# A change to a kernel

A Trainium2 kernel in raw Bass. Each change is traced through the code before it is run; then its result is given, and at the end why.

## The inputs

From the reference program:

~~~python
D_MODEL = 1024
BATCH = 1
SEQ = 2048
DEPTH = 1
CHUNK = 64
N_META = 16
HEAD_DIM = 64
A_HEADS = 8
A_KV_HEADS = 2
A_WINDOW = 128
A_WINDOW_CHUNKS = A_WINDOW // CHUNK
B_HEADS = 8
B_KV_RANK = 128
IDX_HEADS = 8
IDX_DIM = 64
TOPK_MAX = 256
B_Q_BLOCK = 64
D_FF = -(-8 * D_MODEL // (3 * 256)) * 256
DEEPNORM_ALPHA = (2 * DEPTH) ** 0.25
DEEPNORM_BETA = (8 * DEPTH) ** -0.25
A_Q = A_HEADS * HEAD_DIM
A_KV = A_KV_HEADS * HEAD_DIM
B_Q = B_HEADS * HEAD_DIM
IN_COLS = (A_Q, A_KV, A_KV, B_Q, B_KV_RANK, IDX_HEADS * IDX_DIM, IDX_DIM, IDX_HEADS, 2 * D_MODEL)
IN_WIDTH = sum(IN_COLS)
kernel_name = "hybrid_swa_sink_dsa_gated_deepnorm"
_drawn_inputs = setup_inputs
def setup_inputs(seed: int = 0) -> dict:
    key = jax.random.key(seed)
    ks = jax.random.split(key, 24)
    def nrm(k, shape, scale):
        return jax.random.normal(k, shape, jnp.float32) * scale
    beta = DEEPNORM_BETA
    return {
        "x": nrm(ks[0], (BATCH, SEQ, D_MODEL), 1.0),
        "meta_tokens": nrm(ks[1], (N_META, D_MODEL), 1.0),
        "ln0_g": 1.0 + nrm(ks[2], (D_MODEL,), 0.02),
        "ln0_b": nrm(ks[3], (D_MODEL,), 0.02),
        "w_in": nrm(ks[4], (DEPTH, D_MODEL, IN_WIDTH), D_MODEL ** -0.5),
        "b_gate": nrm(ks[5], (DEPTH, 2 * D_MODEL), 0.02),
        "kv_norm_g": 1.0 + nrm(ks[6], (DEPTH, B_KV_RANK), 0.02),
        "w_uk": nrm(ks[7], (DEPTH, B_HEADS, B_KV_RANK, HEAD_DIM), B_KV_RANK ** -0.5),
        "w_uv": nrm(ks[8], (DEPTH, B_HEADS, B_KV_RANK, HEAD_DIM), B_KV_RANK ** -0.5),
        "k_idx_g": 1.0 + nrm(ks[9], (DEPTH, IDX_DIM), 0.02),
        "k_idx_b": nrm(ks[10], (DEPTH, IDX_DIM), 0.02),
        "sinks": nrm(ks[11], (DEPTH, A_HEADS), 0.5),
        "w_o_a": nrm(ks[12], (DEPTH, A_Q, D_MODEL), A_Q ** -0.5 * beta),
        "w_o_b": nrm(ks[13], (DEPTH, B_Q, D_MODEL), B_Q ** -0.5 * beta),
        "w_out": nrm(ks[14], (DEPTH, D_MODEL, D_MODEL), D_MODEL ** -0.5 * beta),
        "ln1_g": 1.0 + nrm(ks[15], (DEPTH, D_MODEL), 0.02),
        "ln1_b": nrm(ks[16], (DEPTH, D_MODEL), 0.02),
        "w_ff_gate": nrm(ks[17], (DEPTH, D_MODEL, D_FF), D_MODEL ** -0.5),
        "w_ff_up": nrm(ks[18], (DEPTH, D_MODEL, D_FF), D_MODEL ** -0.5),
        "w_ff_down": nrm(ks[19], (DEPTH, D_FF, D_MODEL), D_FF ** -0.5 * beta),
        "ln2_g": 1.0 + nrm(ks[20], (DEPTH, D_MODEL), 0.02),
        "ln2_b": nrm(ks[21], (DEPTH, D_MODEL), 0.02),
    }
def setup_inputs(seed=0):
    import zlib
    import numpy as np
    out = dict(_drawn_inputs(seed))
    spreads = {}
    factors = {'meta_tokens': 8.0,
     'b_gate': 8.0,
     'kv_norm_g': 8.0,
     'k_idx_g': 5.134,
     'k_idx_b': 6.364,
     'sinks': 8.0,
     'ln1_g': 2.748,
     'ln1_b': 2.729,
     'ln2_g': 2.953,
     'ln2_b': 2.749}
    for name, (base, spread) in spreads.items():
        noise = np.random.default_rng([zlib.crc32(name.encode()), seed]).standard_normal(out[name].shape)
        drawn = base * np.exp(spread * noise) if base else spread * noise
        out[name] = __import__('jax').numpy.asarray(drawn.astype(out[name].dtype))
    for name, factor in factors.items():
        out[name] = (out[name] * factor).astype(out[name].dtype)
    return out
~~~

## The kernel

This version passes the check below. Parts that the changes do not touch are left out, as marked.

~~~python
from contextlib import ExitStack
import concourse.bass as bass
from concourse import mybir
ALU = mybir.AluOpType
ACT = mybir.ActivationFunctionType
AX = mybir.AxisListType.X
F32 = mybir.dt.float32
F32R = mybir.dt.float32r
I32 = mybir.dt.int32
BF16 = mybir.dt.bfloat16
P = 128
D = 1024
KT = D // P
SEQ = 2048
META = 16
L = SEQ + META
CHUNK = 64
HEADS = 8
# ... lines 19 to 27 left out
LP = L + PAD
# ... lines 29 to 34 left out
WIN = 2 * CHUNK + CHUNK
WA = META + WIN
TINY, TOP = 2.0 ** -126, 3e38
MANTISSA = 23
EXPONENTS = [64, 32, 16, 8, 4, 2, 1]
ROUNDS = len(EXPONENTS) + 1 + MANTISSA
TILES = SEQ // P
STEPS = TILES * HEADS
# ... lines 43 to 50 stand in the diff
OWN_SEARCHES = 3
PRODUCTS = ["A11", "A12", "S2", "S1", "S3", "A22", "S4"]
DOWN = ["A11", "A12", "S2", "S1", "S3", "S4", "A22"]
CELL, NPASS, RING, LEAD = 4 * GROUP, 2, 4, 3
def f32(ap):
    return ap.bitcast(F32)
class Scope(ExitStack):
    def __init__(self, nc, tag):
        super().__init__()
        self.nc, self.tag, self.all_sems = nc, tag, []
    def sb(self, name, shape, dt=F32):
        return self.enter_context(self.nc.sbuf_tensor(f"{self.tag}_{name}", shape, dt))
    def ps(self, name, shape):
        return self.enter_context(self.nc.psum_tensor(f"{self.tag}_{name}", shape, F32))
    def sem(self, name):
        self.all_sems.append(self.enter_context(self.nc.semaphore(f"{self.tag}_{name}")))
        return self.all_sems[-1]
    def sems(self, name, n=2):
        return [self.sem(f"{name}{i}") for i in range(n)]
# ... lines 70 to 78 left out
def width(t):
    return META + P * (t + 1)
# ... lines 81 to 89 left out
def piece_steps():
    def columns(n):
        m, (t, h), q = n + IDX_AHEAD, divmod(n, HEADS), (n + HEADS) // (2 * HEADS)
        index = width(m // HEADS) + 200 if 0 <= m < STEPS else 0
        tally = 2 * width(2 * q + 2) + 3200 if 0 <= q < LATE - 1 else 0
        chosen = [1, 2, 1, 2, 1, 1, 1, 0][h] * width(t + 1) if 0 < t < 2 * LATE - 1 else 0
# ... lines 96 to 114 left out
UNITS, LOADS = unit_order()
LAST_OF_LOAD = {k: max(u for u, x in enumerate(UNITS) if x[2] == k) for k in range(len(LOADS))}
LAST_OF_GROUP = {g: max(u for u, x in enumerate(UNITS) if x[1] == g) for g in range(NG)}
PIECE_STEPS = piece_steps()
def pieces_in(n):
    return [divmod(p, KT) for p in PIECE_STEPS.get(n, [])]
def units_in(n):
# ... lines 122 to 128 stand in the diff
        ident = s.sb("ident", [P, P])
        raw = [s.sb(f"raw{u}", [P, KT, P]) for u in range(2)]
        first_hi, first_lo = s.sb("first_hi", [P, KT, P], F32R), s.sb("first_lo", [P, KT, P], F32R)
        id_ready = s.sem("id_ready")
        first_loaded = s.sems("first_loaded")
        of_units = (s.sems("w_loaded"), s.sem("hi_ready"), s.sem("lo_ready"), s.sem("acc_ready"), s.sem("acc_copied"), s.sems("stored", 3), s.sems("h_loaded"),
                    s.sem("g_loaded"), s.sem("key_loaded"), s.sem("nat_ready"), s.sem("square_ready"), s.sem("var_ready"), s.sem("rstd_ready"),
# ... lines 136 to 142 stand in the diff
        with Scope(nc, "ln") as a:
            xt = [a.sb(f"x{u}", [P, D]) for u in range(2)]
            spare = [late_score[1][:, c // 2, c % 2 * D:c % 2 * D + D] for c in range(4)] + [late_score[0][:, c, 0:D] for c in range(2)]
            raws = [t[:, :, :] for t in raw] + [t.rearrange("p (k c) -> p k c", k=KT) for t in spare]
            hm_hi, hm_lo = a.sb("hm_hi", [P, KT, META], F32R), a.sb("hm_lo", [P, KT, META], F32R)
            held_hi = [a.sb(f"held_hi{c}", [P, KT, P], F32R) for c in range(len(FIRST_CHUNKS))]
            held_lo = [a.sb(f"held_lo{c}", [P, KT, P], F32R) for c in range(len(FIRST_CHUNKS))]
# ... lines 150 to 156 left out
            part = [late_score[0][:, c, D:D + GROUP] for c in range(2)] + [wuk_t[:, :, :].rearrange("p j c -> p (j c)")]
# ... lines 158 to 161 left out
            x_loaded, w_loaded = a.sems("x_loaded"), a.sems("w_loaded", len(FIRST_CHUNKS))
            var_ready, rstd_ready, centered, scaled, h_ready = a.sem("var_ready"), a.sem("rstd_ready"), a.sem("centered"), a.sem("scaled"), a.sem("h_ready")
            h_stored = a.sems("h_stored", 3)
# ... lines 165 to 167 left out
            part_stored, kept_stored = a.sems("part_stored", 3), a.sems("kept_stored")
            next_hi_ready, next_lo_ready = of_units[1], of_units[2]
            TOKENS = [(META + P * i, P, P * i) for i in range(TILES)] + [(0, META, None)]
# ... lines 171 to 174 left out
            def split_of(tiles, meta, i):
                return tiles[i // TPG % 2][:, :, i % TPG * P:i % TPG * P + P] if i < TILES else meta[:, :, :]
            def sums_behind(i):
                return [2 * (i - TPG), 2 * (i - TPG) + 1] if TPG <= i < TILES else []
# ... lines 179 to 184 left out
            with nc.Block() as block:
                @block.sync
                def _(sp):
                    def load(i):
# ... lines 189 to 191 left out
                        sp.dma_start(xt[i % 2][0:n, :], meta_tokens if r is None else x[0, r:r + P, :]).then_inc(x_loaded[i % 2], 16)
                    def store(i):
                        col, n, r = TOKENS[i]
                        sp.wait_ge(h_ready, i + 1)
                        sp.dma_start(h0[col:col + n, :], hb[i % 3][0:n, :]).then_inc(h_stored[i % 3], 16)
                    def store_sum(k):
# ... lines 198 to 200 left out
                        sp.dma_start(proj[row:row + P, col:col + width_of(g)], part[k % 3][:, 0:width_of(g)]).then_inc(part_stored[k % 3], 16)
                    def keep(g):
                        sp.wait_ge(lo_ready, ready_at(g))
                        sp.dma_start(h_kept[g, 0], f32(h_hi[g][:, :, :]).rearrange("p k c -> p (k c)")).then_inc(kept_stored[g], 16)
                        sp.dma_start(h_kept[g, 1], f32(h_lo[g][:, :, :]).rearrange("p k c -> p (k c)")).then_inc(kept_stored[g], 16)
                    load(0)
                    sp.dma_start(gain[:, :], ln0_g.rearrange("(a d) -> a d", a=1).to_broadcast([P, D])).then_inc(gb_loaded, 16)
                    load(1)
                    sp.dma_start(shift[:, :], ln0_b.rearrange("(a d) -> a d", a=1).to_broadcast([P, D])).then_inc(gb_loaded, 16)
                    sp.wait_ge(zero_ready, 1)
                    sp.dma_start(proj[R_KA:R_KA + P, 0:PAD], zeros[:, 0:PAD]).then_inc(zero_stored, 16)
                    for half_cols in range(2):
                        sp.dma_start(v_nat[0:PAD, half_cols * 64:half_cols * 64 + 64], zeros[0:PAD, 0:PAD]).then_inc(zero_stored, 16)
# ... lines 214 to 367 left out
            done_with = a.all_sems
        with Scope(nc, "se") as a:
# ... lines 370 to 384 left out
            w_idx = a.sb("w_idx", [P, TILES, HEADS])
            query_key = a.sb("query_key", [P, L])
            dist = a.sb("dist", [P, L])
            score = late_score
            ints = score[1][:, 0, :].bitcast(I32)
# ... lines 390 to 397 left out
            above, left = a.sb("above", [P, 2]), a.sb("left", [P, 2])
            powers, steps = a.sb("powers", [P, MANTISSA]), a.sb("steps", [P, 2, MANTISSA])
            eights = a.sb("eights", [P, 3, 8])
            half = a.sb("half", [P, 2])
            acc = [a.ps(f"acc{u}", [P, GROUP]) for u in range(2)]
            nat, back = a.ps("nat", [P, 512]), a.ps("back", [P, 512])
            big_i = [a.ps(f"big_i{u}", [P, 1024]) for u in range(2)]
# ... lines 405 to 411 stand in the diff
                many = 1 if width(t) < 400 else max(2, len(blocks(t)))
                size = -(-width(t) // many // META) * META
                return [(a, min(size, width(t) - a)) for a in range(0, width(t), size)]
            idx_at = {item: i for i, item in enumerate((m, b) for m in range(STEPS) for b in range(len(cuts(m // HEADS))))}
            def index_blocks(m):
                return len(cuts(m // HEADS)) if 0 <= m < STEPS else 0
            def handed(q):
                return max(0, q - 1 - OWN_SEARCHES)
            def search_a(n, half):
                q, at = divmod(n + HEADS, 2 * HEADS)
                return (q + 1, 2 * at - 1 + half) if 0 <= q < LATE - 1 else (None, None)
            def search_b(n, half):
                q, at = divmod(n, 2 * HEADS)
                return (q + 1, 2 * at - 1 + half) if 0 <= q < LATE - 1 else (None, None)
            def selected(n):
                t, h = divmod(n, HEADS)
                return (t + 1, h) if 0 < t < 2 * LATE - 1 else (None, None)
            def score_of(t):
                return score[t // 2 % 2][:, t % 2, 0:width(t)]
            def one(tile, c):
                return tile[:, c:c + 1]
            def measured(n):
                if n < HEADS:
                    return {-15: 0, -10: 1}.get(n)
                return n // HEADS + 1 if n % HEADS == 6 and n // HEADS + 1 < 2 * LATE else None
            def flat(tile):
                return tile[:, :, :].rearrange("p k c -> p (k c)")
            with nc.Block() as block:
                @block.sync
                def _(sp):
                    sp.dma_start(wi_all, proj[R_WI:R_WI + HEADS, PAD + META:LP]).then_inc(wi_loaded, 16)
                    sp.dma_start(wuk.rearrange("r (h d) -> r h d", h=HEADS), w_uk[0].rearrange("h r d -> r h d")).then_inc(wi_loaded, 16)
                    sp.dma_start(bias_rows[:, :], b_gate[0].rearrange("(c p) -> c p", p=P)).then_inc(wi_loaded, 16)
                    sp.dma_start(cg[:, :], kv_norm_g.to_broadcast([P, P])).then_inc(g_loaded, 16)
                    sp.dma_start(kg[:, :], k_idx_g.to_broadcast([P, DH])).then_inc(g_loaded, 16)
                    sp.dma_start(kb[:, :], k_idx_b.to_broadcast([P, DH])).then_inc(g_loaded, 16)
                    def load_keys(j):
# ... lines 449 to 451 left out
                        for dst, r, rows in ((cin, R_CB, P), (kin, R_KI, DH), (vin, R_VA, P)):
                            sp.dma_start(dst[0:rows, 0:n], proj[r:r + rows, first + PAD:first + PAD + n]).then_inc(key_loaded, 16)
# ... lines 454 to 456 left out
                    def load_group(g):
                        sp.wait_ge(acc_ready, LAST_OF_GROUP[g + 2] + 1)
                        sp.dma_start(f32(flat(h_hi[g])), h_kept[g, 0]).then_inc(h_loaded[g], 16)
                        sp.dma_start(f32(flat(h_lo[g])), h_kept[g, 1]).then_inc(h_loaded[g], 16)
                    def load_qi(t):
# ... lines 462 to 464 left out
                        for half in range(2):
                            sp.dma_start(qi[half * DH:half * DH + DH, :, :],
                                         proj[R_QI:R_QI + 512, cols].rearrange("(h d) c -> d h c", d=DH)).then_inc(qi_loaded, 16)
                    def store_row(u):
# ... lines 469 to 471 left out
                        sp.dma_start(proj[chunk * P:chunk * P + P, col:col + GROUP], row[u % 3][:, :]).then_inc(stored[u % 3], 16)
# ... lines 473 to 477 left out
                    def store_natural(j):
                        first, n = KEY_TILES[j]
                        sp.wait_ge(square_ready, j + 1)
                        sp.dma_start(v_nat[first + PAD:first + PAD + n, :], vn[0:n, :]).then_inc(v_stored, 16)
                        sp.wait_ge(norm_ready, j + 1)
                        sp.dma_start(c_nat_kept[first:first + n, :], cn[j % 2][0:n, :]).then_inc(n_stored[j % 2], 16)
                    def store_distances(t):
                        sp.wait_ge(dist_ready, t + 1)
                        sp.dma_start(dist_kept[t, :, 0:width(t)], dist[:, 0:width(t)]).then_inc(dist_stored, 16)
# ... lines 487 to 490 left out
                    for n in range(FIRST_STEP, LAST_STEP + 1):
                        m = n + IDX_AHEAD
                        for u in units_in(n):
# ... lines 494 to 499 left out
                                store_row(u - 1)
                            if u < NK:
                                store_natural(u)
                            if 3 <= u < NK + 3:
                                store_keys(u - 3)
                            for r in range(2):
                                if u == LAST_OF_GROUP[r + 2]:
# ... lines 507 to 512 stand in the diff
                        if measured(n - 1) is not None:
                            store_distances(measured(n - 1))
                    store_row(len(UNITS) - 1)
                    for v in range(3):
                        sp.wait_ge(stored[v], 16 * len(range(v, len(UNITS), 3)))
                    sp.wait_ge(v_stored, 16 * NK)
                    for u in range(2):
                        sp.wait_ge(n_stored[u], 16 * len(range(u, NK, 2)))
                        sp.wait_ge(c_stored[u], 32 * len(range(u, NK, 2)))
                    sp.wait_ge(dist_stored, 16 * 2 * LATE)
                @block.gpsimd
                def _(pool):
# ... lines 525 to 551 left out
                    def orient(q, c):
# ... lines 553 to 565 left out
                        pool.sem_inc(sign_ready[c], 1)
                        pool.sem_inc(cand_ready[c], 1)
                    def judge(q, c, r):
# ... lines 569 to 571 left out
                        if r < len(EXPONENTS):
# ... lines 573 to 575 left out
                            pool.tensor_scalar(one(cand, c), one(step, c), down, one(cand, c), ALU.add, ALU.mult).then_inc(cand_ready[c], 1)
                        elif r == len(EXPONENTS):
# ... lines 578 to 586 left out
                            pool.tensor_tensor(one(cand, c), one(cand, c), steps[:, c, 0:1], ALU.add).then_inc(cand_ready[c], 1)
# ... lines 588 to 593 left out
                        else:
# ... lines 595 to 597 left out
                            if i < MANTISSA - 1:
                                pool.tensor_tensor(one(cand, c), one(base, c), one(step, c), ALU.add).then_inc(cand_ready[c], 1)
# ... lines 600 to 605 left out
                    def settle_a(q):
# ... lines 607 to 609 left out
                        pool.sem_inc(kth_ready[0], 1)
                    def settle_first(q):
# ... lines 612 to 614 left out
                        pool.tensor_tensor(fix_cand[:, :], one(kth, 1), steps[:, 1, MANTISSA - 1:MANTISSA], ALU.subtract).then_inc(fix_ready, 1)
# ... lines 616 to 618 left out
                    def settle_second(q):
                        pool.wait_ge(fix_counted, q)
# ... lines 621 to 624 left out
                        pool.tensor_tensor(one(kth, 1), one(kth, 1), one(sign, 1), ALU.mult).then_inc(kth_ready[1], 1)
# ... lines 626 to 634 left out
                    def part_b(n, half):
                        q, r = search_b(n, half)
                        if n > 0 and n % (2 * HEADS) == 0 and half == 0 and n // (2 * HEADS) < LATE:
# ... lines 638 to 646 left out
                    for n in range(FIRST_STEP, LAST_STEP + 1):
# ... lines 648 to 659 left out
                        if m >= 0 and m % HEADS == 4 and m // HEADS + 1 < TILES:
                            low_index(m // HEADS + 1)
                @block.tensor
                def _(pe):
# ... lines 664 to 713 left out
                    def turn_constants():
# ... lines 715 to 717 left out
                        for t in range(TILES):
# ... lines 719 to 734 left out
                def _(act):
# ... lines 736 to 778 left out
                    def orient(q):
                        t = 2 * q + 1
                        act.wait_ge(idx_done, t + 1)
                        if q > 1:
                            act.wait_ge(fix_ready, q - 1)
                        act.activation(junk_s[:, 0:width(t)], score_of(t), ACT.Sign, accum_out=one(count, 1)).then_inc(count_ready[1], 1)
                    def flip(q):
                        t = 2 * q + 1
                        act.wait_ge(sign_ready[1], q)
                        act.activation(score_of(t), score_of(t), ACT.Identity, scale=one(sign, 1))
                        act.drain()
                    def tally(q, r):
                        t, i = 2 * q + 1, r - len(EXPONENTS) - 1
                        if i <= 0:
                            act.wait_ge(cand_ready[1], (len(EXPONENTS) + 2) * (q - 1) + r + 1)
# ... lines 794 to 810 left out
                    act.activation(w_idx[:, :, :], back[:, 0:TILES * HEADS].rearrange("p (t h) -> p t h", h=HEADS), ACT.Copy,
# ... lines 812 to 814 left out
                    for j in range(HEADS // 2):
                        act.activation(wuk_t[:, j, :], nat[:, j * P:j * P + P], ACT.Copy, scale=neg_scale[:, j:j + 1])
# ... lines 817 to 819 left out
                    for n in range(FIRST_STEP, LAST_STEP + 1):
# ... lines 821 to 838 left out
                        if m >= 0 and m % HEADS == 3 and m // HEADS + 1 < TILES:
# ... lines 840 to 843 left out
                def _(dve):
# ... lines 845 to 868 left out
                    def low_keys(j):
                        first, n = KEY_TILES[j]
                        dve.wait_ge(key_hi, j + 1)
                        dve.tensor_tensor(cl[j % 2][:, 0:n], back[:, 0:n], f32(ch[j % 2][:, 0:n]), ALU.subtract)
                        dve.tensor_tensor(ki_lo[:, first:first + n], back[:, P:P + n], f32(ki_hi[:, first:first + n]), ALU.subtract).then_inc(key_lo, 1)
                    def sum_index(m, b):
                        t, h = divmod(m, HEADS)
# ... lines 876 to 881 stand in the diff
                        else:
                            dve.scalar_tensor_tensor(out=out, in0=rel[i % RELS][:, 0:wb], scalar=w_idx[:, t, h:h + 1], in1=out,
                                                     op0=ALU.mult, op1=ALU.add).then_inc(rel_free, 1)
                        dve.drain()
                    def hide(t):
                        dve.memset(score_of(t)[0:DH, width(t) - CHUNK:width(t)], -BIG)
                        dve.drain()
                        dve.sem_inc(idx_done, 1)
                    def orient(q):
                        if handed(q):
                            dve.wait_ge(kth_ready[0], handed(q))
                        dve.tensor_scalar(junk_v[:, 0:width(2 * q)], score_of(2 * q), 0.0, None, ALU.is_ge, ALU.add, accum_out=one(count, 0)).then_inc(count_ready[0], 1)
                    def flip(q):
                        dve.wait_ge(sign_ready[0], q)
# ... lines 896 to 927 left out
                    def tally(q, r):
                        t, own = 2 * q, q <= OWN_SEARCHES
                        if not own or r == 0:
                            dve.wait_ge(cand_ready[0], q + (ROUNDS - 1) * handed(q) + r)
# ... lines 932 to 938 left out
                    def tally_fix(q):
                        t = 2 * q + 1
                        dve.wait_ge(fix_ready, q)
                        dve.tensor_scalar(greater[:, 0:width(t)], score_of(t), fix_cand[:, :], None, ALU.is_ge, ALU.add,
                                          accum_out=fix_count[:, :]).then_inc(fix_counted, 1)
                    def restore(t):
                        c, x = t % 2, score_of(t)
                        if c:
                            dve.wait_ge(kth_ready[1], t // 2)
                        elif t // 2 > OWN_SEARCHES:
                            dve.wait_ge(kth_ready[0], handed(t // 2) + 1)
# ... lines 950 to 1015 left out
                    def distances(t):
                        w = width(t)
                        if t:
                            dve.wait_ge(dist_stored, 16 * t)
# ... lines 1020 to 1025 left out
                        dve.sem_inc(dist_ready, 1)
# ... lines 1027 to 1043 left out
                    for n in range(FIRST_STEP, LAST_STEP + 1):
# ... lines 1045 to 1060 left out
                        for b in range(index_blocks(m))[1:]:
                            sum_index(m, b)
                        if index_blocks(m) and m % HEADS == HEADS - 1:
                            hide(m // HEADS)
                        if t:
                            select(t, at, 1)
                        if n == -15:
                            first_pair()
# ... lines 1069 to 1075 stand in the diff
        c_nat = s.sb("c_nat", [P, 17 * P])
        wuv = s.sb("wuv", [P, HEADS, DH])
        qa, qb = s.sb("qa", [P, HEADS // 2, P]), s.sb("qb", [P, HEADS // 2, P])
        v_win = s.sb("v_win", [WH, 2, P])
        ql_hi, ql_lo = [s.sb(f"ql_hi{u}", [P, HEADS, P], F32R) for u in range(2)], [s.sb(f"ql_lo{u}", [P, HEADS, P], F32R) for u in range(2)]
        p_t = [s.sb(f"p_t{u}", [P, 4, P]) for u in range(PT)]
        ctx_t = s.sb("ctx_t", [P, HEADS, P])
        o_nat = [s.sb(f"o_nat{b}", [P, HEADS * DH]) for b in range(2)]
# ... lines 1084 to 1100 left out
        greater, equal = s.sb("greater", [P, L], BF16), s.sb("equal", [P, L], BF16)
        junk_v, junk_s = s.sb("junk_v", [P, L], BF16), s.sb("junk_s", [P, L], BF16)
        undo = s.sb("undo", [P, 4])
        count, wanted, sign = s.sb("count", [P, 2]), s.sb("wanted", [P, 2]), s.sb("sign", [P, 2])
        step, base, cand = s.sb("step", [P, 2]), s.sb("base", [P, 2]), s.sb("cand", [P, 2])
        kth, fix_count, fix_cand = s.sb("kth", [P, 4]), s.sb("fix_count", [P, 1]), s.sb("fix_cand", [P, 1])
        limit, verdict = s.sb("limit", [P, 1]), s.sb("verdict", [P, 1])
# ... lines 1108 to 1113 stand in the diff
        id_ready, const_ready, w_loaded, c_loaded = s.sem("id_ready"), s.sem("const_ready"), s.sem("w_loaded"), s.sems("c_loaded")
        iota_ready, iota_used = s.sem("iota_ready"), s.sem("iota_used")
        qa_loaded, qb_loaded, v_loaded, dist_loaded = s.sem("qa_loaded"), s.sem("qb_loaded"), s.sem("v_loaded"), s.sems("dist_loaded")
        q_scaled = s.sem("q_scaled")
        count_ready, sign_ready, cand_ready, kth_ready = s.sems("count_ready"), s.sems("sign_ready"), s.sems("cand_ready"), s.sems("kth_ready")
        fix_ready, fix_counted = s.sem("fix_ready"), s.sem("fix_counted")
        log_ready, log_free, u_ready, p_ready = s.sem("log_ready"), s.sem("log_free"), s.sem("u_ready"), s.sem("p_ready")
        turn_ready, turn_free, pt_free = s.sems("turn_ready"), s.sems("turn_free"), s.sems("pt_free", PT)
# ... lines 1122 to 1127 stand in the diff
            return [keys_of[a:a + 4] for a in range(0, len(keys_of), 4)]
        def transposed_in(n):
            t, h = divmod(n, HEADS)
            latents = [("latent", n, f) for f in range(len(fours(t)))]
            cut = (len(latents) + 1) // 2
            first, second = latents[:cut], latents[cut:]
            if h in (2, 4) and t:
# ... lines 1135 to 1155 left out
        turn_order += [("out", TILES - 1, 0), ("out", TILES - 1, 1)]
        turn_at = {item: divmod(i, 2)[::-1] for i, item in enumerate(turn_order)}
        pt_at = {item: divmod(i, PT)[::-1] for i, item in enumerate(x for x in turn_order if x[0] != "out")}
        log_at = {item: i for i, item in enumerate(log_order)}
        misc_order = [("absorbed", 0, 0), ("absorbed", 0, 1)]
        for t in range(TILES):
            misc_order += [("product_b", t - 1)] * (t > 0) + [("absorbed", t + 1, 0), ("absorbed", t + 1, 1)] * (t + 1 < TILES)
            misc_order.append(("product_a", t))
# ... lines 1164 to 1170 stand in the diff
                    return q, n - first - 1
            return None, None
        def nth(q, many):
            return (q - LATE) * many
        def k_of(c, q):
            return 2 * (q % 2) + c
        def one(tile, c):
# ... lines 1178 to 1180 left out
        with nc.Block() as block:
            @block.sync
            def _(sp):
                cols = slice(PAD + META, PAD + META + P)
                sp.dma_start(qb[:, :, :], proj[R_QB:R_QB + 512, cols].rearrange("(j p) c -> p j c", p=P)).then_inc(qb_loaded, 16)
                sp.dma_start(wuv[:, :, :], w_uv[0].rearrange("h r d -> r h d")).then_inc(w_loaded, 16)
                sp.dma_start(sink_u[:, :], sinks.to_broadcast([P, HEADS])).then_inc(w_loaded, 16)
                for half in range(2):
                    sp.dma_start(k_win[half * DH:half * DH + DH, :, 0:META],
                                 proj[R_KA:R_KA + P, PAD:PAD + META].rearrange("(k d) c -> d k c", d=DH)).then_inc(w_loaded, 16)
                sp.dma_start(v_win[0:META, 0, :], v_nat[PAD:PAD + META, :]).then_inc(w_loaded, 16)
# ... lines 1192 to 1198 left out
                def load_distances(t):
                    if t >= 2:
                        sp.wait_ge(log_free, log_at["log", HEADS * (t - 1) - 1, len(blocks(t - 2)) - 1] + 1)
                    sp.dma_start(dist[t % 2][:, 0:width(t)], dist_kept[t, :, 0:width(t)]).then_inc(dist_loaded[t % 2], 16)
                def load_qb(t):
                    sp.wait_ge(misc_ready, misc_at["absorbed", t - 1, 1] + 1)
                    cols = slice(t * P + PAD + META, t * P + PAD + META + P)
                    sp.dma_start(qb[:, :, :], proj[R_QB:R_QB + 512, cols].rearrange("(j p) c -> p j c", p=P)).then_inc(qb_loaded, 16)
                def load_window(t):
# ... lines 1208 to 1211 left out
                    sp.dma_start(qa[:, :, :], proj[R_QA:R_QA + 512, cols].rearrange("(j p) c -> p j c", p=P)).then_inc(qa_loaded, 16)
                    for half in range(2):
                        sp.dma_start(k_win[half * DH:half * DH + DH, :, META:WA],
                                     proj[R_KA:R_KA + P, w0:w0 + WIN].rearrange("(k d) c -> d k c", d=DH)).then_inc(qa_loaded, 16)
                def load_values(t):
# ... lines 1217 to 1219 left out
                    sp.dma_start(v_win[META:WH, 0, :], v_nat[w0:w0 + WH - META, :]).then_inc(v_loaded, 16)
                    sp.dma_start(v_win[:, 1, :], v_nat[w0 + WH - META:w0 + WH - META + WH, :]).then_inc(v_loaded, 16)
                def store(branch, t):
                    sp.wait_ge(out_ready, 2 * t + branch + 1)
                    sp.dma_start(attn[branch * 512:branch * 512 + 512, t * P:t * P + P].rearrange("(j p) c -> p j c", p=P),
                                 o_t[branch][:, :, :]).then_inc(attn_stored, 16)
                load_distances(0)
# ... lines 1227 to 1232 stand in the diff
                            sp.sem_clear(sem)
                    load_qb(t + 1)
                    if 0 < t < 2 * LATE - 1:
                        load_distances(t + 1)
                    load_window(t + 1)
                    if t:
                        store(0, t - 1)
                        store(1, t - 1)
                    load_values(t + 1)
                store(0, TILES - 2)
                store(1, TILES - 2)
                store(0, TILES - 1)
                store(1, TILES - 1)
                sp.wait_ge(attn_stored, 32 * TILES)
            @block.gpsimd
            def _(pool):
# ... lines 1249 to 1283 left out
                def orient(q, c):
# ... lines 1285 to 1297 left out
                    pool.sem_inc(sign_ready[c], 1)
                    pool.sem_inc(cand_ready[c], 1)
                def judge(q, c, r):
# ... lines 1301 to 1303 left out
                    if r < len(EXPONENTS):
# ... lines 1305 to 1307 left out
                        pool.tensor_scalar(one(cand, c), one(step, c), down, one(cand, c), ALU.add, ALU.mult).then_inc(cand_ready[c], 1)
                    elif r == len(EXPONENTS):
# ... lines 1310 to 1318 left out
                        pool.tensor_tensor(one(cand, c), one(cand, c), steps[:, c, 0:1], ALU.add).then_inc(cand_ready[c], 1)
# ... lines 1320 to 1325 left out
                    else:
# ... lines 1327 to 1329 left out
                        if i < MANTISSA - 1:
                            pool.tensor_tensor(one(cand, c), one(base, c), one(step, c), ALU.add).then_inc(cand_ready[c], 1)
# ... lines 1332 to 1337 left out
                def settle_a(q):
# ... lines 1339 to 1341 left out
                    pool.sem_inc(kth_ready[0], 1)
                def settle_first(q):
# ... lines 1344 to 1346 left out
                    pool.tensor_tensor(fix_cand[:, :], one(kth, k_of(1, q)), steps[:, 1, MANTISSA - 1:MANTISSA], ALU.subtract).then_inc(fix_ready, 1)
# ... lines 1348 to 1350 left out
                def settle_second(q):
                    pool.wait_ge(fix_counted, 1 + nth(q, 1))
# ... lines 1353 to 1356 left out
                    pool.tensor_tensor(one(kth, k_of(1, q)), one(kth, k_of(1, q)), one(sign, 1), ALU.mult).then_inc(kth_ready[1], 1)
# ... lines 1358 to 1372 left out
                for n in range(STEPS):
# ... lines 1374 to 1380 left out
                    if h == 4 and t + 1 < TILES:
# ... lines 1382 to 1385 left out
                divisor_b(TILES - 1)
                divide(0, TILES - 1, rden_a)
                divide(1, TILES - 1, rden_b)
            @block.tensor
            def _(pe):
                def absorb(t, n):
# ... lines 1392 to 1396 left out
                    for j in range(HEADS // 2):
                        last = pe.matmul(misc[:, j * P:j * P + P], wuk_t[r, j, :], qb[r, j, :], start=True, stop=True)
# ... lines 1399 to 1423 left out
                def transpose(item):
                    u, k = turn_at[item]
                    kind, n, f = item
                    if kind == "window":
# ... lines 1428 to 1432 left out
                    if kind == "window":
# ... lines 1434 to 1440 left out
                def weigh(item):
                    u, k = turn_at[item]
                    v, _ = pt_at[item]
                    kind, n, f = item
                    if kind == "window" and f == 0:
                        pe.wait_ge(misc_free, misc_at["product_a", n])
                        pe.wait_ge(v_loaded, 32 * (n + 1))
                    if kind == "latent" and f == 0:
# ... lines 1449 to 1451 left out
                    if kind == "window":
# ... lines 1453 to 1462 left out
                    if kind == "window" and f == 3:
# ... lines 1464 to 1486 left out
                for n in range(STEPS):
# ... lines 1488 to 1519 left out
                    if h in (2, 3) and t + 1 < TILES:
# ... lines 1521 to 1527 left out
                transpose_output(0, TILES - 1)
                expand(TILES - 1)
                transpose_output(1, TILES - 1)
            @block.scalar
            def _(act):
# ... lines 1533 to 1549 left out
                def evacuate(item):
                    u, k = turn_at[item]
                    v, kv = pt_at[item]
                    kind, n, f = item
                    four = fours(n // HEADS)[f] if kind == "latent" else [(0, WH)] * 4
# ... lines 1555 to 1569 left out
                    act.sem_inc(misc_free, 1)
                def store(branch, t):
                    u, k = turn_at["out", t, branch]
                    act.wait_ge(turn_ready[u], k + 1)
                    if t:
                        act.wait_ge(attn_stored, 32 * t)
                    act.activation(o_t[branch][:, :, :], turn[u][:, :].rearrange("p (j q) -> p j q", j=4), ACT.Copy).then_inc(turn_free[u], 1)
                    act.drain()
# ... lines 1578 to 1583 stand in the diff
                    act.wait_ge(sign_ready[1], 1 + nth(q, 1))
                    act.activation(late(t), late(t), ACT.Identity, scale=one(sign, 1))
                    act.drain()
                def tally(q, r):
                    t, i = 2 * q + 1, r - len(EXPONENTS) - 1
                    if i <= 0:
                        act.wait_ge(cand_ready[1], r + 1 + nth(q, len(EXPONENTS) + 2))
                    else:
# ... lines 1592 to 1610 left out
                for n in range(STEPS):
# ... lines 1612 to 1621 left out
                    if h in (3, 4) and t + 1 < TILES:
# ... lines 1623 to 1634 left out
                evacuate_product(0, TILES - 1)
                evacuate_context(STEPS - 1)
                store(0, TILES - 1)
                evacuate_product(1, TILES - 1)
                store(1, TILES - 1)
            @block.vector
            def _(dve):
                def latent(n, b):
# ... lines 1643 to 1652 left out
                    if h == 0 and b == 0 and t < 2 * LATE:
# ... lines 1654 to 1690 left out
                def restore(t):
                    c, x = t % 2, late(t)
                    dve.wait_ge(kth_ready[c], 1 + nth(t // 2, 1))
# ... lines 1694 to 1736 left out
                        mask(t)
                def distances(t):
                    w, d = width(t), dist[t % 2]
                    dve.scalar_tensor_tensor(out=d[:, 0:w], in0=query_key[:, 0:w], scalar=float(P * t), in1=equal[:, 0:w], op0=ALU.add, op1=ALU.max)
                    dve.drain()
                    dve.scalar_tensor_tensor(out=d[:, w - P:w], in0=query_key[:, w - P:w], scalar=float(-P * t), in1=d[:, w - P:w],
                                             op0=ALU.subtract, op1=ALU.max, reverse0=True)
# ... lines 1744 to 1749 stand in the diff
                    dve.tensor_scalar(late(2 * q), late(2 * q), one(sign, 0), None, ALU.mult)
                    dve.drain()
                def tally(q, r):
                    t = 2 * q
                    dve.wait_ge(cand_ready[0], r + 1 + nth(q, ROUNDS))
                    dve.tensor_scalar(junk_v[:, 0:width(t)], late(t), one(cand, 0), None, ALU.is_ge, ALU.add,
                                      accum_out=one(count, 0)).then_inc(count_ready[0], 1)
                def tally_fix(q):
                    t = 2 * q + 1
                    dve.wait_ge(fix_ready, 1 + nth(q, 1))
                    dve.tensor_scalar(junk_v[:, 0:width(t)], late(t), fix_cand[:, :], None, ALU.is_ge, ALU.add,
                                      accum_out=fix_count[:, :]).then_inc(fix_counted, 1)
                def search(n):
# ... lines 1763 to 1771 left out
                    if t + 1 >= 2 * LATE and t + 1 < TILES:
# ... lines 1773 to 1796 left out
                for n in range(STEPS):
                    t, h = divmod(n, HEADS)
                    if h == 6 and 2 * LATE <= t + 1 < TILES:
# ... lines 1800 to 1812 left out
                    if h in (3, 4) and t + 1 < TILES:
                        low_absorbed(t + 1, h - 3)
                    search(n)
def mix_and_ffn(nc, proj, attn, h0, h1_turned_d, h1_nat, comb, f_kept, down_comb, w_o_a, w_o_b, w_out, ln1_g, ln1_b, w_gate, w_up, w_down,
                ln2_g, ln2_b, out, outer):
    with Scope(nc, "ff") as s:
# ... lines 1819 to 1861 left out
        w_o_loaded = s.sems("w_o_loaded", KT // 2)
        w_loaded, hi_ready, lo_ready, w_used = s.sems("w_loaded"), s.sems("hi_ready"), s.sems("lo_ready"), s.sems("w_used")
        att_loaded, att_hi_ready, att_lo_ready, h0_loaded = s.sems("att_loaded"), s.sem("att_hi_ready"), s.sem("att_lo_ready"), s.sem("h0_loaded")
        gates_loaded, gates_used = s.sems("gates_loaded"), s.sems("gates_used")
        mix_ready, mix_hi_ready, mix_lo_ready = s.sem("mix_ready"), s.sem("mix_hi_ready"), s.sem("mix_lo_ready")
        pair_free = s.sems("pair_free", TPG)
# ... lines 1868 to 1870 left out
        job_loaded, job_done, job_stored = s.sems("job_loaded"), s.sem("job_done"), s.sems("job_stored")
        h_loaded, h_hi_ready, h_lo_ready = s.sems("h_loaded"), s.sem("h_hi_ready"), s.sem("h_lo_ready")
        raw_loaded, sum_ready, f_hi_ready, f_lo_ready = s.sems("raw_loaded", 3), s.sems("sum_ready"), s.sem("f_hi_ready"), s.sem("f_lo_ready")
        product_ready, snapped, corner_ready, silu_ready, feat_ready = (s.sem("product_ready"), s.sem("snapped"), s.sem("corner_ready"),
                                                                        s.sem("silu_ready"), s.sem("feat_ready"))
        feat_stored = s.sems("feat_stored", 3)
        fsum_ready, fsum_stored = s.sem("fsum_ready"), s.sems("fsum_stored", 4)
        fq_loaded, b_loaded, resid_loaded = s.sems("fq_loaded", 5), s.sems("b_loaded", RING), s.sems("resid_loaded")
# ... lines 1879 to 1909 left out
        after = NI * (NQ - 1)
# ... lines 1911 to 1919 left out
        JOBS = [("h", 0, k) for k in range(TPG)] + list((H_JOBS | W_JOBS).values())
# ... lines 1921 to 1949 left out
        with nc.Block() as block:
            @block.sync
            def _(sp):
# ... lines 1953 to 1956 left out
                def load_gates(g, n):
# ... lines 1958 to 1962 left out
                    for b in range(2):
                        row = n * P + R_GATE + b * D
                        sp.dma_start(gates[u][:, b, :], proj[row:row + P, g * GROUP + PAD + META:(g + 1) * GROUP + PAD + META]).then_inc(gates_loaded[u], 16)
# ... lines 1966 to 1976 left out
                def load_job(i):
                    kind, p, k = JOBS[i]
# ... lines 1979 to 1991 left out
                    for u in range(2):
                        if kind == "h":
# ... lines 1994 to 1997 left out
                def store_job(i):
                    kind, p, k = JOBS[i]
                    src = job_m[i % 2] if i < TPG else job_f
                    to = comb[p] if kind == "h" else down_comb
# ... lines 2002 to 2243 left out
            def _(act):
# ... lines 2245 to 2286 left out
                def load_att(g):
                    if g:
                        act.wait_ge(att_lo_ready, KT * g)
                    for e in range(2):
                        act.dma_start(att[:, 4 * e:4 * e + 4, :], attn[e * 512:e * 512 + 512, g * GROUP:(g + 1) * GROUP].rearrange("(k p) c -> p k c", p=P)).then_inc(att_loaded[e], 16)
                def load_h0(g):
                    if g >= 2:
                        act.wait_ge(nat_stored, 16 * (g - 1))
                    act.dma_start(resid[g % 2], h0[g * GROUP + META:(g + 1) * GROUP + META, :].rearrange("(a p) d -> p a d", p=P)).then_inc(h0_loaded, 16)
# ... lines 2296 to 2828 left out
                for d in range(D_STEPS):
                    down(d)
def build(nc, x, meta_tokens, ln0_g, ln0_b, w_in, b_gate, kv_norm_g, w_uk, w_uv, k_idx_g, k_idx_b, sinks, w_o_a, w_o_b,
          w_out, ln1_g, ln1_b, w_ff_gate, w_ff_up, w_ff_down, ln2_g, ln2_b, out, phases=4):
    h0 = nc.dram_tensor("h0", (L, D), F32, kind="Internal").ap()
    proj = nc.dram_tensor("proj", (4096, LP), F32, kind="Internal").ap()
    v_nat = nc.dram_tensor("v_nat", (LP, P), F32, kind="Internal").ap()
    attn = nc.dram_tensor("attn", (D, SEQ), F32, kind="Internal").ap()
# ... lines 2837 to 2842 stand in the diff
        with Scope(nc, "late") as s:
# ... lines 2844 to 2852 stand in the diff
            comb = nc.dram_tensor("comb", (NPASS, 4, P, 4, GROUP), F32, kind="Internal").ap()
            f_kept = nc.dram_tensor("f_kept", (NPASS, len(PRODUCTS), P, FT // 2, GROUP), F32, kind="Internal").ap()
            down_comb = nc.dram_tensor("down_comb", (4, P, FT // 2, GROUP), F32, kind="Internal").ap()
            mix_and_ffn(nc, proj, attn, h0, h1_turned, h1_nat, comb, f_kept, down_comb, w_o_a[0], w_o_b[0], w_out[0], ln1_g, ln1_b,
                        w_ff_gate[0], w_ff_up[0], w_ff_down[0], ln2_g, ln2_b, out, outer)
_INS = ["x", "meta_tokens", "ln0_g", "ln0_b", "w_in", "b_gate", "kv_norm_g", "w_uk", "w_uv", "k_idx_g", "k_idx_b", "sinks",
        "w_o_a", "w_o_b", "w_out", "ln1_g", "ln1_b", "w_ff_gate", "w_ff_up", "w_ff_down", "ln2_g", "ln2_b"]
def kernel(**inputs):
# ... lines 2861 to 2865 left out
    for name in _INS:
        a = np.ascontiguousarray(inputs[name])
        arrays[f"in_{name}"] = a
        args.append(nc.dram_tensor(f"in_{name}", a.shape, mybir.dt.from_np(a.dtype), kind="ExternalInput").ap())
    args.append(nc.dram_tensor("out_0", (1, SEQ, D), F32, kind="ExternalOutput").ap())
# ... lines 2871 to 2873 left out
~~~

## The check

Each version is built for the chip and then run in the instruction-level simulator with its race detector on. The run must end, and the outputs must be finite and agree with the reference within bounds. A version can fail by a data race, a semaphore race, a deadlock, NaN or inf, wrong values, a read of memory that it has not written, or a refusal by the build. The simulator fills memory that was never written with NaN and refuses most reads of bytes that still belong to an earlier tile.

## Change 1, to the kernel above

~~~diff
--- before.py
+++ after.py
@@ -43,8 +43,8 @@
 WH = WA // 2
 PT = 4
 IDX_AHEAD = 4 * HEADS
-LATE = TILES // 2 - 2
-LATE_STEPS = {LATE: 37, LATE + 1: 71}
+LATE = TILES // 2 - 3
+LATE_STEPS = {LATE: 3, LATE + 1: 37, LATE + 2: 71}
 FIRST_STEP, LAST_STEP = -IDX_AHEAD - 7, max(HEADS * (2 * LATE - 2) + 10, STEPS - IDX_AHEAD + 1)
 RELOAD_STEPS = 1
 WIDEST, RELS = 976, 3
@@ -122,7 +122,7 @@
     return [u for u, c in pieces_in(n) if c == KT - 1]
 def units_behind(n, lag):
     return units_in(n - lag) if n - lag < -IDX_AHEAD else units_in(n - lag - 1) if n - lag > -IDX_AHEAD else []
-def project_and_select(nc, x, meta_tokens, ln0_g, ln0_b, w_in, b_gate, kv_norm_g, k_idx_g, k_idx_b, h0, proj, v_nat, h_kept, c_kept, dist_kept, late_score, w_uk, wuk_t):
+def project_and_select(nc, x, meta_tokens, ln0_g, ln0_b, w_in, b_gate, kv_norm_g, k_idx_g, k_idx_b, h0, proj, v_nat, h_kept, c_kept, dist_kept, late_score, late_kept, w_uk, wuk_t):
     c_nat_kept, c_hi_kept, c_lo_kept = c_kept
     with Scope(nc, "pj") as s:
         h_hi, h_lo = [s.sb(f"h_hi{u}", [P, KT, GROUP], F32R) for u in range(2)], [s.sb(f"h_lo{u}", [P, KT, GROUP], F32R) for u in range(2)]
@@ -136,7 +136,7 @@
                     s.sem("norm_ready"), s.sem("back_ready"), s.sem("key_hi"), s.sem("key_lo"), s.sem("v_stored"), s.sems("n_stored"), s.sems("c_stored"))
         of_search = (s.sem("iota_ready"), s.sem("scale_ready"), s.sem("wi_loaded"), s.sem("wi_ready"), s.sem("widx_ready"), s.sem("qi_loaded"), s.sem("qi_hi"), s.sem("qi_lo"),
                      s.sem("idx_ready"), s.sem("rel_ready"), s.sem("rel_free"), s.sem("idx_done"), s.sems("count_ready"), s.sems("sign_ready"),
-                     s.sems("cand_ready"), s.sems("kth_ready"), s.sem("fix_ready"), s.sem("fix_counted"), s.sem("dist_ready"), s.sem("dist_stored"))
+                     s.sem("late_stored"), s.sems("cand_ready"), s.sems("kth_ready"), s.sem("fix_ready"), s.sem("fix_counted"), s.sem("dist_ready"), s.sem("dist_stored"))
         def columns(chunk):
             first = chunk * P if chunk < SPLIT_CHUNKS else chunk * P - (R_GATE - GATE_COL)
             return w_in[0].rearrange("(k p) c -> p k c", p=P)[:, :, first:first + P]
@@ -405,7 +405,7 @@
             (w_loaded, hi_ready, lo_ready, acc_ready, acc_copied, stored, h_loaded, g_loaded, key_loaded, nat_ready, square_ready, var_ready,
              rstd_ready, norm_ready, back_ready, key_hi, key_lo, v_stored, n_stored, c_stored) = of_units
             (iota_ready, scale_ready, wi_loaded, wi_ready, widx_ready, qi_loaded, qi_hi, qi_lo, idx_ready, rel_ready, rel_free, idx_done, count_ready,
-             sign_ready, cand_ready, kth_ready, fix_ready, fix_counted, dist_ready, dist_stored) = of_search
+             sign_ready, late_stored, cand_ready, kth_ready, fix_ready, fix_counted, dist_ready, dist_stored) = of_search
             KEY_TILES = [(j, min(P, L - j)) for j in range(0, L, P)]
             NK = len(KEY_TILES)
             def cuts(t):
@@ -507,6 +507,9 @@
                                     load_group(r)
                         if m >= 0 and m % HEADS == 5 and m // HEADS + 2 < TILES:
                             load_qi(m // HEADS + 2)
+                        if m == HEADS * (2 * LATE + 2) + 4:
+                            sp.wait_ge(idx_done, 2 * LATE + 2)
+                            sp.dma_start(late_kept, score[LATE % 2][:, :, 0:width(2 * LATE + 1)]).then_inc(late_stored, 16)
                         if n == STEPS // 2:
                             for sem in done_with:
                                 sp.sem_clear(sem)
@@ -876,6 +879,8 @@
                         i = idx_at[m, b]
                         a0, wb = cuts(t)[b]
                         out = score_of(t)[:, a0:a0 + wb]
+                        if (t, h, b) == (2 * LATE + 4, 0, 0):
+                            dve.wait_ge(late_stored, 16)
                         dve.wait_ge(rel_ready, i + 1)
                         if h == 0:
                             dve.tensor_scalar(out, rel[i % RELS][:, 0:wb], w_idx[:, t, h:h + 1], None, ALU.mult).then_inc(rel_free, 1)
@@ -1069,7 +1074,7 @@
                         if measured(n) is not None and n < 0:
                             distances(measured(n))
     return s.all_sems
-def attention(nc, proj, v_nat, wuk_t, w_uv, sinks, attn, c_kept, dist_kept, score, done_with):
+def attention(nc, proj, v_nat, wuk_t, w_uv, sinks, attn, c_kept, dist_kept, score, late_kept, done_with):
     c_nat_kept, c_hi_kept, c_lo_kept = c_kept
     with Scope(nc, "at") as s:
         ident = s.sb("ident", [P, P])
@@ -1108,6 +1113,7 @@
         above, left = s.sb("above", [P, 2]), s.sb("left", [P, 2])
         powers, steps = s.sb("powers", [P, MANTISSA]), s.sb("steps", [P, 2, MANTISSA])
         u_a = s.sb("u_a", [P, HEADS, WA])
+        late_pair = s.sb("late_pair", [P, 2, width(2 * LATE + 1)])
         big_l = [s.ps(f"big_l{u}", [P, 1024]) for u in range(2)]
         turn = [s.ps(f"turn{u}", [P, 512]) for u in range(2)]
         misc, ctx = s.ps("misc", [P, 512]), s.ps("ctx", [P, 4, P])
@@ -1122,6 +1128,7 @@
         ql_hi_ready = s.sem("ql_hi_ready")
         misc_ready, misc_free, ctx_free = s.sem("misc_ready"), s.sem("misc_free"), s.sem("ctx_free")
         sink_used = s.sem("sink_used")
+        late_loaded = s.sem("late_loaded")
         stats_a, exp_a, raw_ready, o_ready, out_ready, attn_stored = s.sem("stats_a"), s.sem("exp_a"), s.sem("raw_ready"), s.sem("o_ready"), s.sem("out_ready"), s.sem("attn_stored")
         def fours(t):
             keys_of = [(a, min(P, width(t) - a)) for a in range(0, width(t), P)]
@@ -1164,7 +1171,7 @@
         misc_order.append(("product_b", TILES - 1))
         misc_at = {item: i for i, item in enumerate(misc_order)}
         def late(t):
-            return score[t // 2 % 2][:, t % 2, 0:width(t)]
+            return (late_pair if t // 2 == LATE else score[t // 2 % 2])[:, t % 2, 0:width(t)]
         def late_round(n):
             for q, first in LATE_STEPS.items():
                 if first <= n <= first + ROUNDS + 2:
@@ -1227,6 +1234,7 @@
                 load_distances(1)
                 load_window(0)
                 load_values(0)
+                sp.dma_start(late_pair[:, :, :], late_kept).then_inc(late_loaded, 16)
                 for t in range(TILES - 1):
                     if t == 1:
                         for sem in done_with:
@@ -1578,6 +1586,8 @@
                     act.sem_inc(out_ready, 1)
                 def orient(q):
                     t = 2 * q + 1
+                    if q == LATE:
+                        act.wait_ge(late_loaded, 16)
                     act.activation(junk_s[:, 0:width(t)], late(t), ACT.Sign, accum_out=one(count, 1)).then_inc(count_ready[1], 1)
                 def flip(q):
                     t = 2 * q + 1
@@ -1744,6 +1754,8 @@
                     dve.drain()
                 def orient(q):
                     t = 2 * q
+                    if q == LATE:
+                        dve.wait_ge(late_loaded, 16)
                     dve.tensor_scalar(junk_v[:, 0:width(t)], late(t), 0.0, None, ALU.is_ge, ALU.add, accum_out=one(count, 0)).then_inc(count_ready[0], 1)
                 def flip(q):
                     dve.wait_ge(sign_ready[0], 1 + nth(q, 1))
@@ -2837,6 +2849,7 @@
     h_kept = nc.dram_tensor("h_kept", (2, 2, P, KT * GROUP), F32, kind="Internal").ap()
     c_kept = (nc.dram_tensor("c_nat_kept", (L, P), F32, kind="Internal").ap(), nc.dram_tensor("c_hi_kept", (P, L), F32, kind="Internal").ap(),
               nc.dram_tensor("c_lo_kept", (P, L), F32, kind="Internal").ap())
+    late_kept = nc.dram_tensor("late_kept", (P, 2, width(2 * LATE + 1)), F32, kind="Internal").ap()
     dist_kept = nc.dram_tensor("dist_kept", (TILES, P, L), F32, kind="Internal").ap()
     with Scope(nc, "out") as outer:
         outer.sems("stored", TPG + 1)
@@ -2844,9 +2857,9 @@
             late_score = [s.sb("score0", [P, 2, L - 2 * P]), s.sb("score1", [P, 2, L])]
             wuk_t = s.sb("wuk_t", [P, HEADS // 2, P])
             done_with = project_and_select(nc, x, meta_tokens, ln0_g, ln0_b, w_in, b_gate, kv_norm_g, k_idx_g, k_idx_b, h0, proj, v_nat, h_kept, c_kept, dist_kept,
-                                          late_score, w_uk, wuk_t)
+                                          late_score, late_kept, w_uk, wuk_t)
             if phases > 2:
-                attention(nc, proj, v_nat, wuk_t, w_uv, sinks, attn, c_kept, dist_kept, late_score, done_with)
+                attention(nc, proj, v_nat, wuk_t, w_uv, sinks, attn, c_kept, dist_kept, late_score, late_kept, done_with)
         if phases > 3:
             h1_turned = nc.dram_tensor("h1_turned", (NG, P, KT, GROUP), F32, kind="Internal").ap()
             h1_nat = nc.dram_tensor("h1_nat", (NG, P, TPG * D), F32, kind="Internal").ap()
~~~

### Trace

1. The diff, hunk by hunk:
 - `LATE` goes 6 to 5 (`TILES` = 16), and `LATE_STEPS` becomes {5: 3, 6: 37, 7: 71}.
 - The two phase signatures gain `late_kept`.
 - Semaphore `late_stored` is added to the `of_search` tuple and to its unpacking.
 - SP stores `score[1][:, :, 0:width(11)]` to DRAM, and DVE waits on `late_stored` before tile 14.
 - The attention phase gains SBUF `late_pair` [P, 2, 1552] and semaphore `late_loaded`. `late(t)` redirects pair 5, one load is added, and `orient` on ACT and on DVE each gains a wait.
 - `build` allocates `late_kept` (P, 2, 1552) and passes it on.

2. Semaphore tuple. The producer order is `idx_done`, `count_ready`, `sign_ready`, `late_stored`, `cand_ready`. The unpacking reads `count_ready, sign_ready, late_stored, cand_ready`, so the positions agree. `s.sem` appends to `all_sems`, so `late_stored` is among the `done_with` semaphores that SP clears at t = 1 of attention. Its only wait is on DVE in the earlier Block.

3. Shapes. `width(11)` = 16 + 128·12 = 1552 and `width(10)` = 1424. The destination (P, 2, 1552) matches the source slice. `score1` is [P, 2, 2064], so the slice is inside it. Pair 6 uses `score0`, whose width is 2064 − 256 = 1808 = `width(13)`. Pair 7 uses `score1` at `width(15)` = 2064. Both fit.

4. Are columns 1424:1552 of slot 0 ever written? Tile 10 writes only up to 1424, and the earlier tiles of that slot, 2 and 6, are narrower. The norm phase uses `late_score[1][:, c // 2, c % 2 * D:c % 2 * D + D]` for c = 0 to 3 as raw weight buffers, so slot 0 columns 0 to 2047 belong to them. `ints` also views slot 0 at full width. The bytes have writers in the same tensor, although the lines that issue those loads are left out. In attention `late(10)` reads only 0:1424, so stale columns are carried but never used.

5. Store timing. `m == HEADS * (2 * LATE + 2) + 4` gives m = 100, n = 68. `sp.wait_ge(idx_done, 12)` needs `hide(0)` to `hide(11)`; `hide(11)` runs at m = 95, n = 63. DVE drains before `sem_inc(idx_done, 1)`, so both tiles are in memory. Could SP be stuck before it? The printed waits on its path belong to earlier steps, such as `store_distances` of the previous step, and none depends on tile 14.

6. Who overwrites `score[1]` after n = 63? Tiles 12 and 13 have t // 2 % 2 = 0 and use `score[0]`. Tile 14 starts at m = 112, n = 80. There `(t, h, b) == (14, 0, 0)` waits `late_stored` ≥ 16, the full count of one DMA. Tile 15 follows on the same engine. Do the in-phase searches flip pair 5? `search_a` and `search_b` require q < `LATE - 1` = 4, so the pair q + 1 is at most 4. `selected` requires t < 9, so tile 9 is the last restored. The stored scores are therefore raw, unflipped ones.

7. `score[0]` reuse. Tile 8 is selected during n = 56 to 63, and tile 12 starts at n = 64. Tile 9 is selected during 64 to 71, and tile 13 starts at m = 104, n = 72. The accesses are in step order on DVE.

8. Counts with `LATE` = 5. `measured` yields tiles 0 and 1, then n = 14, 22, ..., 70 for tiles 2 to 9: ten stores, against `16 * 2 * LATE` = 160. They match. In attention the loads are 0 and 1, then t + 1 for 0 < t < 9, so tiles 2 to 9. From tile 10, `distances` computes them. `handed(4)` = 0, so the tally of pair 4 waits for 4 + r and its restore waits for 1. `LAST_STEP` = max(74, 97) = 97, unchanged.

9. Does `piece_steps` move? Its `tally` and `chosen` terms shrink, so units can be placed elsewhere. SP, PE, ACT and DVE derive from the same `PIECE_STEPS`, and the printed thresholds use `LAST_OF_GROUP`. The placement lines are left out; no printed constant conflicts.

10. Load in attention. The DRAM bytes were confirmed by `late_stored`, on which DVE waited in the previous Block, before attention's Block begins. `late_pair` is filled once and +16 is waited on by DVE `orient(5)` and ACT `orient(5)`, the first readers on each engine. Later flips, tallies and restores follow on those engines. GpSimd does not touch `late_pair`, so it needs no such wait.

11. Rounds. `ROUNDS` = 7 + 1 + 23 = 31, so a search spans first to first + 33: 3 to 36, 37 to 70, 71 to 104. There is no overlap. `nth(q, 1)` is 0, 1, 2, so the `kth_ready` waits are 1, 2, 3 and the order is kept. Pair 5 settles by n = 36, long before tile 10 is selected around n = 72.

12. State slots. `k_of(c, q)` = 2·(q % 2) + c gives pair 5 columns 2 and 3, pair 6 columns 0 and 1, pair 7 columns 2 and 3 again. Is `kth` overwritten before use? Tiles 10 and 11 are selected in steps 72 to 87. Pair 7 settles near 103, after that use. `undo` is also [P, 4]. If it were filled at orientation, pair 7 at step 71 would overwrite what tiles 10 and 11 still need; filled at settling it would be safe. The lines that write it are left out, so this stays an open risk and not a finding.

13. Distances buffer. `distances(10)` runs at step 78 (h = 6, t + 1 = 10) and rewrites `dist[0]`, last used by tile 8 in steps 62 to 69. Tile 11 does the same with `dist[1]` after tile 9. The parity spacing is that of the later tiles.

14. Space. `late_pair` adds 2·1552·4 = 12416 bytes per partition. The attention total cannot be formed, since many allocations are left out. The exact width suggests a fitted budget. All new operands are fp32, in SBUF for ACT and DVE and in SBUF or DRAM for a plain DMA, which is legal.

15. Weighing. The riskiest new access is the overwrite of `score[1]` by tile 14 against the DRAM store. `dve.wait_ge(late_stored, 16)` closes it, and `late_loaded` closes the reload. What remains is unseen: the moment `undo` is written, and the SBUF total. No printed line leads to a failure, so the forecast is a pass, with wrong values or a build refusal as the alternatives.

Verdict before the run: it passes the check (chance of passing: 66 in 100).

### Result

The version produced NaN or inf.

~~~text
NonfiniteError: late_score1 has 16384 nan elements, 4.123711340206185%
~~~

## Trying a fix

The message finds 16384 NaN elements in `late_score1`, which is 128 partitions times 128 columns. They are 4.1237 percent of 128·2·1552 = 397312 elements, exactly the source of the added `sp.dma_start(late_kept, score[LATE % 2][:, :, 0:width(2 * LATE + 1)])`. Tile 10 in slot 0 ends at `width(10)` = 1424, so the store also reads columns 1424:1552. Step 4 takes those bytes as harmless; they hold no score. Likely `ints`, which views that slot as int32, left small negative integers whose bits read as NaN, but its writer is left out. A repair can move each slot at its own width, on the store and equally on the reload, since the gap in `late_kept` is then unwritten. Two DMAs each way raise both counts to 32. Filling the gap would only carry unused data.

~~~diff
--- before.py
+++ after.py
@@ -510,5 +510,6 @@
                         if m == HEADS * (2 * LATE + 2) + 4:
                             sp.wait_ge(idx_done, 2 * LATE + 2)
-                            sp.dma_start(late_kept, score[LATE % 2][:, :, 0:width(2 * LATE + 1)]).then_inc(late_stored, 16)
+                            for slot in range(2):
+                                sp.dma_start(late_kept[:, slot, 0:width(2 * LATE + slot)], score_of(2 * LATE + slot)).then_inc(late_stored, 16)
                         if n == STEPS // 2:
                             for sem in done_with:
@@ -881,5 +882,5 @@
                         out = score_of(t)[:, a0:a0 + wb]
                         if (t, h, b) == (2 * LATE + 4, 0, 0):
-                            dve.wait_ge(late_stored, 16)
+                            dve.wait_ge(late_stored, 32)
                         dve.wait_ge(rel_ready, i + 1)
                         if h == 0:
@@ -1235,5 +1236,6 @@
                 load_window(0)
                 load_values(0)
-                sp.dma_start(late_pair[:, :, :], late_kept).then_inc(late_loaded, 16)
+                for slot in range(2):
+                    sp.dma_start(late(2 * LATE + slot), late_kept[:, slot, 0:width(2 * LATE + slot)]).then_inc(late_loaded, 16)
                 for t in range(TILES - 1):
                     if t == 1:
@@ -1588,5 +1590,5 @@
                     t = 2 * q + 1
                     if q == LATE:
-                        act.wait_ge(late_loaded, 16)
+                        act.wait_ge(late_loaded, 32)
                     act.activation(junk_s[:, 0:width(t)], late(t), ACT.Sign, accum_out=one(count, 1)).then_inc(count_ready[1], 1)
                 def flip(q):
@@ -1756,5 +1758,5 @@
                     t = 2 * q
                     if q == LATE:
-                        dve.wait_ge(late_loaded, 16)
+                        dve.wait_ge(late_loaded, 32)
                     dve.tensor_scalar(junk_v[:, 0:width(t)], late(t), 0.0, None, ALU.is_ge, ALU.add, accum_out=one(count, 0)).then_inc(count_ready[0], 1)
                 def flip(q):
~~~

Each DMA now covers only `width(10)` = 1424 or `width(11)` = 1552 columns, all written by the index sums, and `late(t)` never reads the gap. All three waits ask for 32, the total of two increments of 16, and no allocation changes. The remaining risk is attention, which the stop may have hidden: the left-out writer of `undo` may let pair 7 overwrite the state of pair 5 at step 71. A pass is more likely than not. Chance of passing: 72 in 100.

The patched version passed the check.

The run confirms that moving each slot at its own width clears the NaN. It does not show who wrote the bad bits (the `ints` origin stays a guess at left-out lines), and the patched version was not run on a chip. The patch removes the over-wide read and adds no order beyond the second DMA's count on each side. The change keeps all it set out to do. The reload hunk was never run apart from the store hunk.

## Why change 1 failed

The deciding rule comes from the message: this check rejects NaN in the bytes that a copy takes, whether or not anyone uses them later. Before the change no printed line copied `score[1]` as one block. The printed readers of scores went through `score_of(t)` or `late(t)`, both cut at `width(t)`, so the tail beyond a tile was never taken.

By the code, a chip's results would not be harmed: the printed readers of pair 5 use `late(t)`, so the tail is copied and ignored. The patch therefore changes no result there: it stops an unused copy and only makes the check quiet.

The trace in hindsight. Step 4 had the right place and the right number, then closed it wrongly. It said "The bytes have writers in the same tensor" and "stale columns are carried but never used". That answers whether the bytes were written and whether the result depends on them. It does not answer whether they hold finite fp32 values, which a copy of them needs under this check.

The same step named `ints` as a full-width view of slot 0 and did not ask what its bits mean as fp32. The printed `bitcast(I32)` shows that the tail may hold integer bits, and `query_key` beside it hints at signed differences. The two widths worked out in step 3 showed that no score has covered the last 128 copied columns of slot 0 when the copy runs; tile 14 does so later.

Step 15 named the overwrite by tile 14 as the riskiest access and left the over-wide source out. Its sentence "No printed line leads to a failure" was false: the printed store is that line. The two risks left open, `undo` in step 12 and the space in step 14, are the same in the patched version, which built and passed.

To carry over. When a change spills a buffer with slots of different valid widths in one rectangular DMA, compare the copied width with what each slot's last writer filled. Also ask whether the remainder can hold non-finite bits, for instance through an integer view or because it was never written, even if nobody reads it later.
